# A change to a kernel

A Trainium2 kernel in Tile. Each change is traced through the code before it is run; then its result is given, and at the end why.

## The inputs

From the reference program:

~~~python
D_MODEL = 1024
BATCH = 1
SEQ = 256
DEPTH = 2
N_A = DEPTH // 2
N_B = DEPTH - N_A
N_DENSE = (DEPTH + 1) // 2
N_MOE = DEPTH // 2
CONV_WIDTH = 3
HEAD_DIM = 64
N_HEADS = D_MODEL // (2 * HEAD_DIM)
V_DIM = 2 * HEAD_DIM
D_FF = 256 * ((8 * D_MODEL // 3 + 255) // 256)
N_EXPERTS = 8
TOP_K = 2
D_FF_EXPERT = 7 * D_MODEL // 2
Q_BLOCK = 128
EPS = 1e-6
kernel_name = "yoco_shortconv_diffattn_moe"
_drawn_inputs = setup_inputs
def setup_inputs(seed: int = 0) -> dict:
    key = jax.random.key(seed)
    ks = jax.random.split(key, 24)
    D = D_MODEL
    f32 = jnp.float32
    def nrm(k, shape, scale):
        return jax.random.normal(k, shape, f32) * scale
    def gain(k, shape):
        return 1.0 + 0.02 * jax.random.normal(k, shape, f32)
    kv_width = 2 * N_HEADS * HEAD_DIM + N_HEADS * V_DIM
    return {
        "x": jax.random.normal(ks[0], (BATCH, SEQ, D), f32),
        "ln_mix": gain(ks[1], (DEPTH, D)),
        "ln_ffn": gain(ks[2], (DEPTH, D)),
        "conv_w_in": nrm(ks[3], (N_A, D, 3 * D), D ** -0.5),
        "conv_w": nrm(ks[4], (N_A, CONV_WIDTH, D), CONV_WIDTH ** -0.5),
        "conv_w_out": nrm(ks[5], (N_A, D, D), D ** -0.5),
        "ln_kv": gain(ks[6], (D,)),
        "w_kv": nrm(ks[7], (D, kv_width), D ** -0.5),
        "k_norm": gain(ks[8], (HEAD_DIM,)),
        "attn_w_q": nrm(ks[9], (N_B, D, 2 * N_HEADS * HEAD_DIM), D ** -0.5),
        "q_norm": gain(ks[10], (N_B, HEAD_DIM)),
        "lam_params": nrm(ks[11], (N_B, 4, HEAD_DIM), 0.1),
        "sub_norm": gain(ks[12], (N_B, V_DIM)),
        "attn_w_o": nrm(ks[13], (N_B, N_HEADS * V_DIM, D), (N_HEADS * V_DIM) ** -0.5),
        "ffn_w_gu": nrm(ks[14], (N_DENSE, D, 2 * D_FF), D ** -0.5),
        "ffn_w_down": nrm(ks[15], (N_DENSE, D_FF, D), D_FF ** -0.5),
        "router_w": nrm(ks[16], (N_MOE, D, N_EXPERTS), D ** -0.5),
        "moe_w_gu": nrm(ks[17], (N_MOE, N_EXPERTS, D, 2 * D_FF_EXPERT), D ** -0.5),
        "moe_w_down": nrm(ks[18], (N_MOE, N_EXPERTS, D_FF_EXPERT, D), D_FF_EXPERT ** -0.5),
    }
def setup_inputs(seed=0):
    import zlib
    import numpy as np
    out = dict(_drawn_inputs(seed))
    spreads = {}
    factors = {'ln_kv': 2.851, 'k_norm': 4.676, 'q_norm': 2.86, 'sub_norm': 3.72}
    for name, (base, spread) in spreads.items():
        noise = np.random.default_rng([zlib.crc32(name.encode()), seed]).standard_normal(out[name].shape)
        drawn = base * np.exp(spread * noise) if base else spread * noise
        out[name] = __import__('jax').numpy.asarray(drawn.astype(out[name].dtype))
    for name, factor in factors.items():
        out[name] = (out[name] * factor).astype(out[name].dtype)
    return out
~~~

## The kernel

This version passes the check below. Parts that the changes do not touch are left out, as marked.

~~~python
import math
from contextlib import ExitStack
from functools import partial
import concourse.bass as bass
import concourse.tile as tile
from concourse import mybir
from concourse._compat import with_exitstack
from concourse.masks import make_identity
F32 = mybir.dt.float32
F32R = mybir.dt.float32r
I32 = mybir.dt.int32
AF = mybir.ActivationFunctionType
ALU = mybir.AluOpType
AX = mybir.AxisListType
PSUM = bass.MemoryType.PSUM
P = 128
EPS = 1e-6
# ... lines 18 to 24 stand in the diff
TURNS = [0, 5, 1, 2, 3, 4, 6, 7]
LIGHT = 5
CONV = [6, 7, 10, 13]
ATTENTION = [
    0, 4, 7, 15, 9, 19.01, 21.01, 27.01, 26, 26.01, 27, 32.01, 32, 34, 39, 41, 42, 44, 49, 46, 46.01, 54, 55, 75.03,
    68, 40, 53.02, 52, 70, 56, 63.01, 56.01, 64, 66.02, 72.01, 71, 75.02, 75.04, 75.05, 75.06, 76, 81.02, 86, 90.01,
    89, 98, 72, 81.01, 92.01, 100, 76.01, 83, 82.01, 93, 92, 98.01, 96.01, 103, 103.01, 105.01, 105, 118, 10, 10.01,
# ... lines 32 to 40 left out
def trunk(ctx: ExitStack, tc: tile.TileContext, x, ln_mix, ln_ffn, conv_w_in, conv_w, conv_w_out,
# ... lines 42 to 44 left out
    D = x.shape[2]
    KD = D // P
    NT = x.shape[1] // P
    NE = moe_w_gu.shape[1]
    FE = moe_w_down.shape[2]
    F = ffn_w_down.shape[1]
    PE, ACT, DVE = mybir.EngineType.PE, mybir.EngineType.Activation, mybir.EngineType.DVE
    LAM_INIT = 0.8 - 0.6 * math.exp(-0.3)
    assert NT == 2 and KD == 8
    const = ctx.enter_context(tc.tile_pool(name="const", bufs=1))
    small = ctx.enter_context(tc.tile_pool(name="small", bufs=4))
# ... lines 56 to 58 left out
    hTp = ctx.enter_context(tc.tile_pool(name="hT", bufs=3))
    pairs = ctx.enter_context(tc.tile_pool(name="pairs", bufs=PAIRS))
    rooms = ctx.enter_context(tc.tile_pool(name="rooms", bufs=ROOMS))
    n_ = [0]
    def nm(s):
        n_[0] += 1
        return f"{s}_{n_[0]}"
    def room(*dims, dt=F32, pool=rooms):
        t = pool.tile([P, 2048], F32, tag="raw", name=nm("room"))
        t = t.bitcast(dt) if dt is not F32 else t
        names = "abc"[:len(dims)]
        spec = f"p ({' '.join(names)}) -> p {' '.join(names)}"
        return t[:, :math.prod(dims)].rearrange(spec, **dict(zip(names, dims)))
# ... lines 72 to 79 left out
    def load(src, pieces=1, pool=None):
        if not isinstance(src, tuple):
            m = src.shape[1] // 2
            src = (src[:, :m], src[:, m:])
        got = []
        for part in src:
# ... lines 86 to 98 left out
    def quarter(v, g, place):
        n, b = len(v), v[0].shape[1]
        hi, lo = place()
        got = [tuple(i[:, j * b:(j + 1) * b] for i in (hi, lo)) for j in range(n)]
# ... lines 103 to 125 left out
    def halves(v, g=None, fine=False, pool=()):
        got = []
# ... lines 128 to 150 left out
    def rows(acc, aT, w, first, last, outer="all", f0=0, at=(), cuts=CUTS):
# ... lines 152 to 166 left out
    xs = [const.tile([P, D], F32, tag=f"x{t}", name=f"x{t}") for t in range(NT)]
# ... lines 168 to 182 left out
    for i, src in ((0, k_norm), (1, q_norm[0])):
# ... lines 184 to 188 left out
    ident = const.tile([P, P], F32, tag="ident", name="ident")
# ... lines 190 to 192 left out
    def turned(rows_, name):
        n = rows_.shape[0]
        got = const.tile([P, n], F32, tag=name, name=name)
# ... lines 196 to 200 left out
    for _ in range(WARM):
# ... lines 202 to 209 left out
        nc.vector.tensor_reduce(ls, lpm, axis=AX.X, op=ALU.add)
# ... lines 211 to 215 left out
    def rstd_of(ss, n, scale, pre=None):
        r = small.tile([P, 16], F32, tag="rstd", name=nm("rstd"), bufs=6)[:, :n]
# ... lines 218 to 220 left out
        nc.gpsimd.tensor_scalar(r, ss, scale, EPS, op0=ALU.mult, op1=ALU.add)
# ... lines 222 to 229 left out
        nc.scalar.activation(hi, ps, AF.Copy, scale=g)
# ... lines 231 to 235 left out
    def new_T():
        return tuple(hTp.tile([P, KD, P], F32R, tag="hT" + i, name=nm("hT" + i)) for i in "hl")
    def untransposed(t):
        return t.rearrange("p k n -> p (k n)")
# ... lines 240 to 244 left out
    class Norm:
        def __init__(self):
            self.hT, self.r = {}, {}
        def half(self, t, b, acc=None):
# ... lines 249 to 252 left out
            pt = bank3()
# ... lines 254 to 259 left out
        def turn(self, t, b, acc=None):
            def run():
                with tc.high_priority():
                    self.half(t, b, acc)
            return run
# ... lines 265 to 275 left out
    nc.sync.dma_start(lp, bass.AP(tensor=lam_params.tensor, offset=lam_params.offset, ap=[[0, P], [64, 4], [1, 64]]))
# ... lines 277 to 280 left out
    def in_tile(c0, at=(), v=None):
# ... lines 282 to 284 left out
    def to_T(src, dst):
        pt = bank3()
# ... lines 287 to 305 left out
    def scaled(ps, i):
        got = [bc_[:, i, t] for t in range(NT)]
# ... lines 308 to 310 left out
    at = [(CONV[0], N.turn(1, 0)), (CONV[1], N.turn(1, 1)), (CONV[2], N.rms(0)), (CONV[3], N.rms(1))]
# ... lines 312 to 325 left out
        at = [(3, conv(h, 0, u)), (6, conv(h, 1, u))]
# ... lines 327 to 333 left out
    def glu_T(a, n, ah, al):
        m = n // P
        pt = bank3()
        for k in range(m):
            nc.tensor.transpose(pt[:, k], a[:, k * P:(k + 1) * P], ident)
        ah, al = (i.rearrange("p (k n) -> p k n", n=P) for i in (ah, al))
# ... lines 340 to 344 left out
    groups = [(f, min(512, F - f)) for f in range(0, F, 512)]
    groups.insert(1, groups.pop())
    pend = None
    for gi, (f, n) in enumerate(groups):
# ... lines 349 to 357 left out
        for t in range(NT):
            a = act_[:, 2 * (gi % 2) + t]
            nc.scalar.activation(a[:, :n], pg[t][:, :n], AF.Silu, scale=N.r[t])
            act.append(a)
        pu = [bank() for _ in range(NT)]
        cols(pu, N.of, halves(load(col_src(ffn_w_gu[0], F + f, n)), g_ffn0))
        for t in range(NT):
            nc.vector.scalar_tensor_tensor(act[t][:, :n], pu[t][:, :n], N.r[t], act[t][:, :n],
                                           op0=ALU.mult, op1=ALU.mult)
        aT = []
        def turn_act(n=n, act=act, aT=aT, gi=gi):
            for t in range(NT):
                aT.append(glu_T(act[t], n, aT_[gi % 2][:, t, 0], aT_[gi % 2][:, t, 1]))
        if pend:
            rows(acc, pend[0], halves(load(row_src(ffn_w_down[0], pend[1], pend[2]))), gi == 1, False,
# ... lines 373 to 377 left out
    rows(acc, pend[0], halves(load(row_src(ffn_w_down[0], pend[1], pend[2]))), False, True, "hh",
         at=[(10, N2.turn(0, 0, acc)), (12, N2.turn(0, 1, acc))])
    N = N2
    places[:] = [[in_split] * 4]
    local = ctx.enter_context(tc.tile_pool(name="local", bufs=2, reuse_waits="tile"))
    misc = room(2, 1024)
    heads = [room(2, 4, NT * P, dt=F32R) for _ in range(3)]
    weights = [None, room(4, 2, NT * P)]
# ... lines 386 to 394 stand in the diff
    class Normed:
        def __init__(self, ps, groups, width, pre):
            self.ps, self.groups, self.width = ps, groups, width
            sq_[0] += 1
            sq = misc[:, 0, sq_[0] % 2 * 512:sq_[0] % 2 * 512 + 512]
            nc.scalar.activation(sq, ps, AF.Square)
            ss = small.tile([P, 8], F32, tag="gss", name=nm("gss"))[:, :groups]
            nc.vector.tensor_reduce(ss, sq.rearrange("p (g w) -> p g w", w=width), axis=AX.X, op=ALU.add)
            self.r = rstd_of(ss, groups, 1.0 / width, pre)
        def scale(self):
            g, w = self.groups, self.width
            self.kn = local.tile([P, 512], F32, tag="act", name=nm("kn"))
            nc.vector.tensor_tensor(self.kn.rearrange("p (g w) -> p g w", w=w),
                                    self.ps.rearrange("p (g w) -> p g w", w=w),
                                    self.r[:, :, None].to_broadcast([P, g, w]), op=ALU.mult)
        def turn(self, g, hi, lo):
            pt = bank3()
            for k in range(4):
                nc.tensor.transpose(pt[:, k], self.kn[:, k * P:(k + 1) * P], ident)
            evac_by(hi, lo, pt, g)
    class Heads:
        def __init__(self, ps, g, room):
            self.ps, self.g, self.n = ps, g, {}
            self.h, self.l = room[:, 0], room[:, 1]
        def norm(self, t):
            def run():
                self.n[t] = Normed(self.ps[t], 8, 64, N.r[t].to_broadcast([P, 8]))
            return run
        def scale(self, t):
            return lambda: self.n[t].scale()
        def turn(self, t):
            s = slice(t * P, (t + 1) * P)
            return lambda: self.n[t].turn(self.g, self.h[:, :, s], self.l[:, :, s])
    def value(ps, t, room):
        return lambda: evac_by(room[:, 2 * t], room[:, 2 * t + 1], ps[t], N.r[t])
    class Softmax:
        def __init__(self, q, k, t):
            self.q, self.k, self.t, self.nk = q, k, t, (t + 1) * P
            self.mx = small.tile([P, 8], F32, tag="mx", name=nm("mx"))
            self.sm = {}
        def scores(self, h0, n):
            q, k, nk = self.q, self.k, self.nk
            qs = slice(self.t * P, (self.t + 1) * P)
            def run():
# ... lines 439 to 444 left out
                for h in range(h0, h0 + n):
                    for c in range(2):
                        s = weights[self.t][:, h, c]
                        nc.vector.tensor_tensor_reduce(
                            out=s, in0=ps[c][:, (h - h0) * nk:(h - h0 + 1) * nk], in1=mask[:, 2 * P - nk:],
                            scale=1.0, scalar=-3.0e38, op0=ALU.add, op1=ALU.max,
# ... lines 451 to 474 left out
        def turn(self):
            n = self.t + 1
            self.ph, self.pl = probs[self.t][:, 0], probs[self.t][:, 1]
            for b in range(n):
                pt = bank3()
                for j in range(4):
                    h, kb = divmod(4 * b + j, n)
                    nc.tensor.transpose(pt[:, j], self.sm[h, 0][:, kb * P:(kb + 1) * P], ident)
                evac(self.ph[:, 4 * b:4 * b + 4], self.pl[:, 4 * b:4 * b + 4], pt)
    mixed = {}
    def mix(sm, v, i):
        def run():
            n = sm.t + 1
            po = bank()
# ... lines 489 to 501 left out
    src = [(w_kv, 0, g_kv), (wq, 0, g_mix1), (w_kv, 512, g_kv), (wq, 512, g_mix1), (w_kv, D, g_kv),
# ... lines 503 to 509 left out
    oT = [new_T() for _ in range(NT)]
    def part(i, j, f):
        return lambda: w_[i][j][f]()
    events = (
        N.turn(1, 0, acc), N.turn(1, 1, acc), N.rms(0), N.rms(1),
        k0.norm(0), k0.norm(1), k0.scale(0), k0.turn(0), k0.scale(1), k0.turn(1),
        q0.norm(0), q0.norm(1), q0.scale(0), q0.turn(0), q0.scale(1), q0.turn(1),
        s00.scores(0, 4), s00.join, s00.combine, s01.scores(0, 2), s01.scores(2, 2), s01.join, s01.combine,
        s00.turn, s01.turn,
        k1.norm(0), k1.norm(1), k1.scale(0), k1.turn(0), k1.scale(1), k1.turn(1),
        q1.norm(0), q1.norm(1), q1.scale(0), q1.turn(0), q1.scale(1), q1.turn(1),
        s10.scores(0, 4), s10.join, s10.combine, s11.scores(0, 2), s11.scores(2, 2), s11.join, s11.combine,
        s10.turn, s11.turn,
# ... lines 523 to 525 left out
        *(part(i, j, f) for i in range(1, 8) for j in range(4) for f in (1, 2)))
# ... lines 527 to 530 left out
                if 16 * i <= p < 16 * i + 16]
    def of_(i):
        return [p for q in w_[i] for p in q[0]]
    chunks = [(f, min(1024, FE - f)) for f in range(0, FE, 1024)]
    ring, ahead = [0], []
    def new_room():
        i = ORDER[ring[0] % len(ORDER)]
# ... lines 538 to 543 stand in the diff
        src = w.rearrange("(k p) (two n) -> k p two n", p=P, two=2)[:, :, :, f:f + n]
        if n == 1024:
            return [[src[k][:, i] for i in range(2)] for k in range(KD)], [src[k] for k in range(KD)]
        return [[src[k + i] for i in range(2)] for k in range(0, KD, 2)], [None] * (KD // 2)
    def down_rooms(w, f, n):
        src = w[f:f + n].rearrange("(r i p) n -> r p i n", p=P, i=2)
        return [[src[r][:, i] for i in range(2)] for r in range(n // 256)], [src[r] for r in range(n // 256)]
    def load_room(parts, both):
        halves_, whole = new_room()
        if both is not None and whole is not None:
            nc.sync.dma_start(whole, both)
        else:
            for h, src in zip(halves_, parts):
                nc.sync.dma_start(h.rearrange("p (a b) -> p a b", a=src.shape[1]) if len(src.shape) == 3 else h, src)
        return halves_
# ... lines 559 to 572 stand in the diff
    numbers = {}
    def weights_of(e):
        if e == 0:
            return moe_w_gu[0, 0], moe_w_down[0, 0]
        return tuple(w[0, bass.ds(numbers[e], 1)].rearrange("o d n -> (o d) n") for w in (moe_w_gu, moe_w_down))
    def all_rooms():
        late_ = []
        for e in range(NE):
            for g, d in expert_rooms(*weights_of(e), e == NE - 1):
# ... lines 582 to 584 left out
        yield from late_
    srcs = all_rooms()
    def fetch(n):
        for _ in range(n):
            ahead.append(load_room(*next(srcs)))
    def next_room():
# ... lines 591 to 599 stand in the diff
    nc.gpsimd.affine_select(tri, ones, pattern=[[1, P]], compare_op=ALU.is_ge, fill=0.0, base=-1,
                            channel_multiplier=-1)
    lower = local.tile([P, NE, NE], F32, tag="lower", name="lower", bufs=1)
    nc.gpsimd.memset(lower, 1.0)
    nc.gpsimd.affine_select(lower, lower, pattern=[[1, NE], [-1, NE]], compare_op=ALU.is_ge, fill=0.0,
                            base=-1, channel_multiplier=0)
    hh = [untransposed(i) for i in new_T()]
    hl = room(NT, D, dt=F32R)
    hl = [hl[:, t] for t in range(NT)]
    hf = [untransposed(i).bitcast(F32) for i in new_T()]
    posm = local.tile([P, NT, NE], F32, tag="posm", name="posm", bufs=1)
    gate = local.tile([P, NT, NE], F32, tag="gate", name="gate", bufs=1)
    class Route:
        def __init__(self, t):
            self.t, self.xg = t, {}
            self.hf = hf[t].rearrange("p (k n) -> p k n", n=P)
# ... lines 616 to 621 stand in the diff
            nc.vector.tensor_mul(self.xg[b], xs[self.t][:, s], g_row[b])
        def high(self, b):
            s = slice(b * 512, b * 512 + 512)
            nc.scalar.activation(hh[self.t][:, s], self.xg[b], AF.Copy)
        def low(self, b):
            s = slice(b * 512, b * 512 + 512)
            nc.vector.tensor_sub(hl[self.t][:, s], self.xg[b], hh[self.t][:, s].bitcast(F32))
        def turn(self, b):
            self.pt = bank3()
            for k in range(4):
                nc.tensor.transpose(self.pt[:, k], xs[self.t][:, (4 * b + k) * P:(4 * b + k + 1) * P], ident)
        def turned(self, b):
            nc.scalar.activation(self.hf[:, 4 * b:4 * b + 4], self.pt, AF.Copy)
        def rms(self):
            for b in range(2):
                nc.scalar.activation(hf[0][:, :512], xs[self.t][:, b * 512:b * 512 + 512], AF.Square,
# ... lines 638 to 643 stand in the diff
            for k in range(4 * b, 4 * b + 4):
                nc.tensor.matmul(self.pl[:, :NE], self.hf[:, k], wr[:, k], start=k == 0, stop=k == KD - 1)
        def choose(self):
            self.lg = pl = small.tile([P, NE], F32, tag="lg", name=nm("lg"))
            nc.vector.tensor_copy(pl, self.pl[:, :NE])
            other = pl[:, None, :].to_broadcast([P, NE, NE])
            own = pl[:, :, None].to_broadcast([P, NE, NE])
            gt = small.tile([P, NE, NE], F32, tag="gt", name=nm("gt"), bufs=2)
            nc.vector.tensor_tensor(gt, other, own, op=ALU.is_gt)
            eq = small.tile([P, NE, NE], F32, tag="eq", name=nm("eq"), bufs=2)
            nc.vector.tensor_tensor(eq, other, own, op=ALU.is_equal)
# ... lines 655 to 657 left out
            nc.vector.tensor_reduce(rank, gt, axis=AX.X, op=ALU.add)
            self.sel = local.tile([P, NE], F32, tag=f"sel{self.t}", name=nm("sel"), bufs=1)
            nc.vector.tensor_scalar(self.sel, rank, 2.0, None, op0=ALU.is_lt)
        def place(self):
            pp = bank()
            for t in range(self.t + 1):
                nc.tensor.matmul(pp[:, :NE], tri if t == self.t else ones, way[t].sel, start=t == 0, stop=t == self.t)
            self.pp = pp
        def placed(self):
            pp = self.pp
            nc.vector.scalar_tensor_tensor(posm[:, self.t], pp[:, :NE], 1.0, self.sel, op0=ALU.add, op1=ALU.mult)
        def gates(self):
            nc.vector.tensor_scalar(self.lg, self.lg, self.rstd, None, op0=ALU.mult)
            mx = small.tile([P, 1], F32, tag="lmx", name=nm("lmx"))
            nc.vector.tensor_reduce(mx, self.lg, axis=AX.X, op=ALU.max, negate=True)
            self.e = small.tile([P, NE], F32, tag="e", name=nm("e"))
            nc.scalar.activation(self.e, self.lg, AF.Exp, bias=mx)
        def gated(self):
# ... lines 676 to 678 left out
            nc.vector.tensor_reduce(es, e, axis=AX.X, op=ALU.add)
            nc.vector.reciprocal(es, es)
            nc.vector.tensor_scalar(gate[:, self.t], e, es, None, op0=ALU.mult)
    way = [Route(t) for t in range(NT)]
    class Gather:
        def __init__(self, pos, banks=None, at_once=4):
            self.pos, self.banks, self.n = pos, banks, at_once
            self.oh, self.ps = [], {}
            self.xe = xe_[0]
# ... lines 688 to 694 stand in the diff
            if t == 0:
                ps = self.banks[b // n % 2] if self.banks else bank("A")
                self.ps[b] = ps[:, :n * SLOTS].rearrange("p (j s) -> p j s", s=SLOTS)
            for j in range(n):
                for i, part in enumerate((hh[t], hl[t])):
                    nc.tensor.matmul(self.ps[b][:, j], part[:, (b + j) * P:(b + j + 1) * P], self.oh[t][:, :SLOTS],
                                     start=t + i + j == 0, stop=t == NT - 1 and i == 1 and j == n - 1)
        def out(self, b):
            if b // self.n % 2:
# ... lines 704 to 738 stand in the diff
    xe_ = [keep[:, i * KD * SLOTS:(i + 1) * KD * SLOTS].rearrange("p (k s) -> p k s", s=SLOTS) for i in range(2)]
    every = keep[:, 2 * KD * SLOTS:2 * KD * SLOTS + GROUPS * P].rearrange("p (g n) -> p g n", n=P)
    twice = keep[:, 15 * P:]
    acc2 = accs()
    with tc.manual_schedule(engines={PE, ACT, DVE}):
        W0, W1 = way
        g0 = Gather(pos_of(0), at_once=AT_ONCE)
# ... lines 746 to 751 left out
        g_row = [local.tile([P, 512], F32, tag="a" + i, name=nm("g_row"), bufs=1) for i in "hl"]
        for b in range(2):
            nc.sync.dma_start(g_row[b], bass.AP(tensor=ln_ffn.tensor, offset=ln_ffn[1].offset + b * 512,
                                                ap=[[0, P], [1, 512]]))
        fetch(12)
        rows(acc2, oT, of_(6), True, False, "hk", 0, at(6))
        def warm(n):
            pw = bank()
            for _ in range(3 if n == 0 else 0):
                nc.tensor.transpose(pw[:, :P], ident, ident)
            for _ in range(n):
                nc.tensor.matmul(pw, hh[0][:, :P], hh[0][:, :512], start=True, stop=True)
        events += sorted(zip(ROUTE, (
            *(partial(f, b) for w in way for f in (w.residual, w.gain, w.high, w.low, w.turn, w.turned, w.products)
              for b in range(2)),
            *(f for w in way for f in (w.rms, w.choose, w.place, w.placed, w.gates, w.gated)),
            *(partial(g0.one_hot, t) for t in range(NT)),
            *(partial(g0.products, b, t) for t in range(NT) for b in range(0, KD, AT_ONCE)),
            *(partial(g0.out, b) for b in range(0, KD, AT_ONCE)),
            *(partial(warm, n) for n in N_WARM))),
            key=lambda e: e[0])
        rows(acc2, oT, of_(7), False, True, "kh", 4, at(7))
        run_at(at(8), 0)
    gu_ = [bank("A") for _ in range(GROUPS)]
    misc_ = [bank("A"), bank("B")]
    acc_ = [bank("B") for _ in range(GROUPS)]
    for g in range(GROUPS):
        nc.gpsimd.tensor_copy(every[:, g].rearrange("p (j s) -> p j s", s=GROUP),
                              ident[:, None, g * GROUP:(g + 1) * GROUP].to_broadcast([P, P // GROUP, GROUP]))
    a_ = [local.tile([P, 512], F32, tag="a" + i, name=nm("a" + i), bufs=1) for i in "hl"]
    aT_e = local.tile([P, 4, GROUPS, 64], F32, tag="aTe", name="aTe", bufs=1)
    H = P // 2
    y_ = untransposed(hTp.tile([P, KD, P], F32R, tag="hTh", name=nm("y"))).bitcast(F32)
    nc.gpsimd.memset(y_[SLOTS:], 0.0)
    nc.gpsimd.memset(a_[1][H:], 0.0)
    def a_of(g):
# ... lines 788 to 797 stand in the diff
            for _ in range(8 * n // 1024):
                r = rooms_of()
                run_at(at, i)
                i += 1
                for k in ([i - 1] if n == 1024 else [2 * i - 2, 2 * i - 1]):
                    for g in self.groups:
                        x = self.xe[:, k, g * GROUP:(g + 1) * GROUP]
                        for j in range(4):
                            if n == 1024:
                                w = r[j // 2][:, j % 2 * h:j % 2 * h + h]
                            else:
                                w = r[k % 2][:, j * h:j * h + h]
                            nc.tensor.matmul(gu_[g][32 * j:32 * j + 32, :h], x, w, start=k == 0, stop=k == KD - 1)
        def act(self, n):
# ... lines 812 to 819 stand in the diff
            w = P * ((len(self.groups) + 1) // 2)
            for b in range(0, m, 2):
                ps = misc_[b // 2].rearrange("p (c s) -> p c s", c=2)
                for c in range(2):
                    for i in range(w // P):
                        nc.tensor.transpose(ps[:, c, i * P:(i + 1) * P], a_[i][:, (b + c) * P:(b + c + 1) * P], ident)
            for b in range(0, m, 2):
                ps = misc_[b // 2].rearrange("p (c s) -> p c s", c=2)
                w = H * len(self.groups)
                dst = aT_e[:, b:b + 2].rearrange("p c g s -> p c (g s)")[:, :, :w]
                if b:
# ... lines 831 to 845 stand in the diff
                r = rooms_of()
                for g in self.groups:
                    for j in range(4):
                        b, c = divmod(2 * i + j % 2, m)
                        nc.tensor.matmul(acc_[g][32 * j:32 * j + 32], aT_e[:, c, g, b * GROUP:(b + 1) * GROUP],
                                         r[j % 2][:, j // 2 * 512:j // 2 * 512 + 512],
                                         start=first and i == 0, stop=last and i == m - 1)
        def take(self, h):
            c = slice(h * 512, h * 512 + 512)
            if h == 0:
                self.y = [untransposed(i) for i in new_T()]
            yh, yl = self.y
            if len(self.groups) < GROUPS:
                for g in self.groups:
                    s, ps = slice(H * g, H * g + H), acc_[g][H * h:H * h + H]
                    evac(yh[s, c], yl[s, c], ps)
                return
            for g in self.groups:
                to = y_[g * GROUP:(g + 1) * GROUP, c]
                nc.scalar.activation(to, acc_[g][64 * h:64 * h + 32], AF.Copy)
                nc.vector.tensor_add(to, acc_[g][64 * h + 32:64 * h + 64], to)
            evac(yh[:, c], yl[:, c], y_[:, c])
        def add(self, h, t):
# ... lines 869 to 876 stand in the diff
            queue.dma_start(out[0, t * P:(t + 1) * P, c:c + n], xs[t][:, c:c + n])
    def groups_of(e):
        return GROUPS if e < 0 or TURNS[e] < LIGHT else GROUPS - 1
    def experts(todo, slots, rooms_of, gates, late=None):
        seq = [(e, i) for e in todo for i in range(len(chunks))]
        pend, later, ex = None, [], {}
        for e, i in seq:
# ... lines 884 to 890 stand in the diff
            if pend:
                pe, pi = pend
                ex[pe].down(chunks[pi][1], rooms_of, pi == 0, pi == len(chunks) - 1)
                if pi == len(chunks) - 1:
                    x = ex.pop(pe)
                    x.take(0)
                    x.take(1)
                    later += [partial(x.add, h, t) for h in range(2) for t in range(NT)]
            elif late:
# ... lines 900 to 916 stand in the diff
    room_for = small.tile([P, NE], F32, tag="roomfor", name="room_for", bufs=1)
    by_turn = [small.tile([P, 2, NE], F32, tag=f"byturn{t}", name=f"by_turn{t}", bufs=1) for t in range(NT)]
    def late():
        pc = misc_[0]
        for t in range(NT):
            nc.tensor.matmul(pc[:, :NE], ones, way[t].sel, start=t == 0, stop=t == NT - 1)
# ... lines 923 to 927 left out
        other = key[:, None, :].to_broadcast([P, NE, NE])
        own = key[:, :, None].to_broadcast([P, NE, NE])
        gt = small.tile([P, NE, NE], F32, tag="gt", name=nm("gt"), bufs=2)
        nc.vector.tensor_tensor(gt, other, own, op=ALU.is_gt)
        eq = small.tile([P, NE, NE], F32, tag="eq", name=nm("eq"), bufs=2)
        nc.vector.tensor_tensor(eq, other, own, op=ALU.is_equal)
# ... lines 934 to 936 left out
        nc.vector.tensor_reduce(rank, gt, axis=AX.X, op=ALU.add)
        light = small.tile([P, NE], F32, tag="light", name="light", bufs=1)
        nc.vector.tensor_scalar(light, rank, LIGHT - 0.5, float(GROUP), op0=ALU.is_gt, op1=ALU.mult)
        nc.vector.tensor_scalar(room_for, light, -1.0, float(SLOTS), op0=ALU.mult, op1=ALU.add)
        nc.vector.tensor_add(cnt, cnt, light)
        most = small.tile([P, 1], F32, tag="most", name="most", bufs=1)
        nc.vector.tensor_reduce(most, cnt, axis=AX.X, op=ALU.max)
# ... lines 944 to 947 left out
        def in_turn(to, of):
            p = small.tile([P, NE, NE], F32, tag="gt", name=nm("gt"), bufs=2)
            nc.vector.tensor_tensor(p, whose, of[:, None, :].to_broadcast([P, NE, NE]), op=ALU.mult)
            nc.vector.tensor_reduce(to, p, axis=AX.X, op=ALU.add)
        number = small.tile([P, NE], F32, tag="number", name="number", bufs=1)
        in_turn(number, iota[:, :NE])
        nc.vector.tensor_scalar(number, number, -1.0, None, op0=ALU.add)
        nc.vector.tensor_copy(number_i, number)
        for t in range(NT):
            in_turn(by_turn[t][:, 0], posm[:, t])
            in_turn(by_turn[t][:, 1], gate[:, t])
        for e in range(1, NE):
            numbers[e] = nc.values_load(number_i[:1, e:e + 1], engines=(mybir.EngineType.SP,), min_val=0, max_val=NE - 1)
    with tc.manual_schedule(engines={PE, ACT, DVE}):
        slots[0] = g0
        experts(range(NE), slots, next_room, lambda e: [by_turn[t][:, 1, e:e + 1] for t in range(NT)], late)
    n_most = nc.values_load(most_i[:1, :1], min_val=0, max_val=NT * P)
    with tc.If(n_most > SLOTS):
        for more in range(0, NT * P - (GROUPS - 1) * GROUP, SLOTS):
            ctr = small.tile([P, 1], F32, tag="ctr", name=nm("ctr"), bufs=1)
            nc.vector.memset(ctr, 1.0)
            with tc.For_i(0, NE, 1) as i:
                me = small.tile([P, NE], F32, tag="me", name=nm("me"), bufs=1)
                nc.vector.tensor_scalar(me, iota[:, :NE], ctr, None, op0=ALU.is_equal)
                nc.vector.tensor_scalar(ctr, ctr, 1.0, None, op0=ALU.add)
                after = small.tile([P, NT, NE], F32, tag="after", name=nm("after"), bufs=1)
                nc.vector.scalar_tensor_tensor(after, posm, -float(more), room_for[:, None, :].to_broadcast([P, NT, NE]),
                                               op0=ALU.add, op1=ALU.subtract)
                pg_ = small.tile([P, 2, NT, NE], F32, tag="pg", name=nm("pg_"), bufs=1)
                for j, src in enumerate((after, gate)):
                    nc.vector.tensor_tensor(pg_[:, j], src, me[:, None, :].to_broadcast([P, NT, NE]), op=ALU.mult)
                one = small.tile([P, 2, NT], F32, tag="one", name=nm("one"), bufs=1)
                nc.vector.tensor_reduce(one, pg_, axis=AX.X, op=ALU.add)
# ... lines 981 to 991 stand in the diff
_OUTS = [((1, 256, 1024), 'float32')]
def kernel(**inputs):
    import numpy as _np
    import concourse.bacc as _bacc
    import concourse.tile as _tile
    from concourse import mybir as _mybir
# ... lines 998 to 1000 left out
    for name in _INS:
        a = _np.ascontiguousarray(inputs[name])
        arrays[f"in_{name}_dram"] = a
        args.append(nc.dram_tensor(f"in_{name}_dram", a.shape, _mybir.dt.from_np(a.dtype), kind="ExternalInput").ap())
    for i, (shape, dtype) in enumerate(_OUTS):
        dt = _mybir.dt.from_np(_np.dtype(dtype))
        args.append(nc.dram_tensor(f"out_{i}_dram", shape, dt, kind="ExternalOutput").ap())
# ... lines 1008 to 1010 left out
    got = tuple(r.results[0][f"out_{i}_dram"] for i in range(len(_OUTS)))
    return got[0]
~~~

## The check

Each version is built for the chip and then run in the instruction-level simulator with its race detector on. The run must end, and the outputs must be finite and agree with the reference within bounds. A version can fail by a data race, a semaphore race, a deadlock, NaN or inf, wrong values, a read of memory that it has not written, or a refusal by the build. The simulator fills memory that was never written with NaN and refuses most reads of bytes that still belong to an earlier tile. Tile gives a tile its slot at its first write; tiles of one tag take their slots in the order in which the code first writes them, while other ready work may be reordered; a deadlock over slots is found when the kernel is built.

## Change 1, to the kernel above

~~~diff
--- before.py
+++ after.py
@@ -18,7 +18,7 @@
 NEG = -1e30
 CUTS = [(0, 512), (512, 512)]
 SPLIT, RAW, ROOMS, PAIRS = 4, 5, 7, 5
-ORDER = "BBYYYXXXBBXXBYYSSSS"
+ORDER = "BBYYYXXXBBXXBYYSSSSXH"
 WARM, N_WARM = 14, (0, 2, 2, 4)
 GROUP, GROUPS, AT_ONCE = 32, 3, 2
 SLOTS = GROUP * GROUPS
@@ -386,9 +386,10 @@
     probs = [None, room(2, 8, P, dt=F32R)]
     values = [room(4, 512, dt=F32R, pool=pairs) for _ in range(2)]
     weights[0] = misc[:, 1].rearrange("p (h c n) -> p h c n", h=4, c=2)
-    probs[0] = room(2, 4, P, dt=F32R)
+    shared = room(2, 1024)
+    probs[0] = shared.bitcast(F32R)[:, 0].rearrange("p (i h n) -> p i h n", i=2, h=4)
     sq_ = [0]
-    mask = local.tile([P, 2 * P], F32, tag="mask", name="mask", bufs=1)
+    mask = shared[:, 1, :2 * P]
     nc.gpsimd.memset(mask, 0.0)
     nc.gpsimd.affine_select(mask[:, P:], mask[:, P:], pattern=[[-1, P]], compare_op=ALU.is_ge,
                             fill=NEG, base=0, channel_multiplier=1)
@@ -538,6 +539,8 @@
         ring[0] += 1
         if i == "S":
             return [split.tile([P, 1024], F32R, tag=j, name=nm(j)).bitcast(F32) for j in ("hi", "lo")], None
+        if i == "H":
+            return [untransposed(t).bitcast(F32) for t in new_T()], None
         whole = room(2, 1024, pool={"X": rooms, "Y": pairs, "B": rawp}[i])
         return [whole[:, j] for j in range(2)], whole
     def gate_up_rooms(w, f, n):
@@ -559,14 +562,12 @@
     def expert_rooms(gu, down, last):
         todo = [(list(zip(*gate_up_rooms(gu, f, n))), list(zip(*down_rooms(down, f, n)))) for f, n in chunks]
         if last:
-            f, n = chunks[-1]
-            src = down[f:f + n].rearrange("(i j p) n -> i p j n", p=P, j=2)
-            todo[-1] = todo[-1][0], [([src[i][:, :, h * 512:h * 512 + 512] for i in range(2)], None) for h in range(2)]
+            todo[-1] = todo[-1][0], [(parts, None) for parts, _ in todo[-1][1]]
         return todo
     def in_order(experts_):
         got, late_ = [], []
         for gu, down in experts_:
-            for g, d in expert_rooms(gu, down, True):
+            for g, d in expert_rooms(gu, down, False):
                 got += g + late_
                 late_ = d
         return got + late_
@@ -591,9 +592,15 @@
         if not ahead:
             fetch(1)
         return ahead.pop(0)
-    iota = local.tile([P, P], F32, tag="iota", name="iota", bufs=1)
-    nc.gpsimd.iota(iota, pattern=[[1, P]], base=1, channel_multiplier=0,
+    iota = local.tile([P, NT * P], F32, tag="iota", name="iota", bufs=1)
+    nc.gpsimd.iota(iota, pattern=[[1, NT * P]], base=1, channel_multiplier=0,
                    allow_small_or_imprecise_dtypes=True)
+    info = [small.tile([P, 2], F32, tag=f"info{t}", name=f"info{t}", bufs=1) for t in range(NT)]
+    for t in range(NT):
+        nc.gpsimd.iota(info[t][:, :1], pattern=[[1, 1]], base=t * P + 1, channel_multiplier=1,
+                       allow_small_or_imprecise_dtypes=True)
+    dram = ctx.enter_context(tc.tile_pool(name="dram", bufs=1, space=bass.MemoryType.DRAM))
+    before = dram.tile([NT * P, D], F32, name="before")
     ones = local.tile([P, P], F32, tag="ones", name="ones", bufs=1)
     nc.gpsimd.memset(ones, 1.0)
     tri = local.tile([P, P], F32, tag="tri", name="tri", bufs=1)
@@ -616,6 +623,8 @@
             self.ss = small.tile([P, 2], F32, tag="ss2", name=nm("ss"))
         def residual(self, b):
             residual(acc2, self.t, b)
+            if b:
+                nc.sync.dma_start(before[self.t * P:self.t * P + P], xs[self.t])
         def gain(self, b):
             s = slice(b * 512, b * 512 + 512)
             self.xg[b] = local.tile([P, 512], F32, tag="act", name=nm("xg"))
@@ -638,6 +647,7 @@
                                      accum_out=self.ss[:, b:b + 1])
             nc.gpsimd.tensor_tensor(self.ss[:, 0:1], self.ss[:, 0:1], self.ss[:, 1:2], op=ALU.add)
             self.rstd = rstd_of(self.ss[:, 0:1], 1, 1.0 / D)
+            nc.gpsimd.tensor_copy(info[self.t][:, 1:], self.rstd)
         def products(self, b):
             if b == 0:
                 self.pl = bank()
@@ -688,7 +698,7 @@
             xe_.append(xe_.pop(0))
         def one_hot(self, t):
             o = local.tile([P, P], F32R, tag="oh", name=nm("oh"))
-            nc.vector.tensor_scalar(o, iota, self.pos[t], None, op0=ALU.is_equal)
+            nc.vector.tensor_scalar(o, iota[:, :P], self.pos[t], None, op0=ALU.is_equal)
             self.oh.append(o)
         def products(self, b, t):
             n = self.n
@@ -704,35 +714,73 @@
                 nc.vector.tensor_copy(self.xe[:, b:b + self.n], self.ps[b])
             else:
                 nc.scalar.activation(self.xe[:, b:b + self.n], self.ps[b], AF.Copy)
-        def back(self, pb, groups):
-            back = local.tile([P, NT * P], F32R, tag="back", name=nm("back"))
+        def back(self, pb):
+            self.way = local.tile([P, NT * P], F32R, tag="back", name=nm("back"))
             oh = [o.bitcast(F32) for o in self.oh]
             for t in range(NT):
-                o = oh[t]
-                if len(groups) < GROUPS:
-                    o = twice
-                    nc.vector.tensor_copy(o.rearrange("p (g i s) -> p g i s", g=2, i=2),
-                                          oh[t][:, :H].rearrange("p (g s) -> p g s", g=2)[:, :, None, :]
-                                          .to_broadcast([P, 2, 2, GROUP]))
-                nc.tensor.transpose(pb[:, t * P:(t + 1) * P], o, ident)
-            nc.scalar.activation(back, pb[:, :NT * P], AF.Copy)
+                nc.tensor.transpose(pb[:, t * P:(t + 1) * P], oh[t], ident)
             n = NT * P
             for t in range(NT):
                 nc.tensor.matmul(pb[:, n:n + 1], oh[t], way[t].rstd, start=t == 0, stop=t == NT - 1)
-            own = small.tile([P, 1], F32, tag="own", name=nm("own"))
-            nc.vector.tensor_copy(own, pb[:, n:n + 1])
-            n += 1
+            self.own = small.tile([P, 1], F32, tag="own", name=nm("own"))
+            nc.vector.tensor_copy(self.own, pb[:, n:n + 1])
+            nc.scalar.activation(self.way, pb[:, :NT * P], AF.Copy)
+        def factors(self, pb):
             for g in range(GROUPS):
-                nc.tensor.matmul(pb[:, n + g:n + g + 1], every[:, g], own, start=True, stop=True)
-            r = small.tile([P, GROUPS], F32, tag="re", name=nm("re"))
-            nc.vector.tensor_copy(r, pb[:, n:n + GROUPS])
-            return back, r
-        def steps(self):
-            def some(b):
+                nc.tensor.matmul(pb[:, g:g + 1], every[:, g], self.own, start=True, stop=True)
+            self.r = small.tile([P, GROUPS], F32, tag="re", name=nm("re"))
+            nc.vector.tensor_copy(self.r, pb[:, :GROUPS])
+    class Fetch:
+        r = None
+        def __init__(self, pos, groups):
+            self.pos, self.groups = pos, groups
+            self.xe = xe_[0]
+            xe_.append(xe_.pop(0))
+        def one_hot(self):
+            self.oh = []
+            for t in range(NT):
+                o = local.tile([P, P], F32, tag="oh", name=nm("oh"))
+                nc.vector.tensor_scalar(o, iota[:, :P], self.pos[t], None, op0=ALU.is_equal)
+                self.oh.append(o)
+        def numbers(self):
+            pb = misc_[0]
+            n = 2
+            for t in range(NT):
+                nc.tensor.matmul(pb[:, :n], self.oh[t], info[t], start=t == 0, stop=t == NT - 1)
+            if self.groups < GROUPS:
                 for t in range(NT):
-                    self.products(b, t)
-                self.out(b)
-            return [lambda: [self.one_hot(t) for t in range(NT)], *(partial(some, b) for b in range(0, KD, self.n))]
+                    nc.vector.tensor_copy(twice.rearrange("p (g i s) -> p g i s", g=2, i=2),
+                                          self.oh[t][:, :H].rearrange("p (g s) -> p g s", g=2)[:, :, None, :]
+                                          .to_broadcast([P, 2, 2, GROUP]))
+                    nc.tensor.matmul(pb[:, 2:3], twice, info[t][:, :1], start=t == 0, stop=t == NT - 1)
+                n = 3
+            got = small.tile([P, 4], F32, tag="got", name=nm("got"))
+            nc.vector.tensor_copy(got[:, :n], pb[:, :n])
+            self.got = got
+            number = small.tile([P, 1], I32, tag="tokens", name=nm("tokens"))
+            nc.vector.tensor_scalar(number, got[:, :1], -1.0, 0.0, op0=ALU.add, op1=ALU.max)
+            m = self.groups * GROUP
+            nc.gpsimd.indirect_dma_start(out=rows_[:m], out_offset=None, in_=before[:, :],
+                                         in_offset=bass.IndirectOffsetOnAxis(ap=number[:m, :1], axis=0))
+            self.way = local.tile([P, NT * P], F32R, tag="back", name=nm("back"))
+            nc.vector.tensor_scalar(self.way, iota, got[:, n - 1 if n == 3 else 0:][:, :1], None, op0=ALU.is_equal)
+        def scale(self):
+            m = self.groups * GROUP
+            nc.scalar.activation(rows_[:m], rows_[:m], AF.Copy, scale=self.got[:m, 1:2])
+        def turn(self, b):
+            pt = misc_[b].rearrange("p (k n) -> p k n", n=P)
+            for k in range(4):
+                nc.tensor.transpose(pt[:, k], rows_[:, (4 * b + k) * P:(4 * b + k + 1) * P], ident)
+            for k in range(4):
+                dst, g = self.xe[:, 4 * b + k], g_ffn1[:, 4 * b + k:4 * b + k + 1]
+                if k % 2:
+                    nc.vector.tensor_scalar(dst, pt[:, k, :SLOTS], g, None, op0=ALU.mult)
+                else:
+                    nc.scalar.activation(dst, pt[:, k, :SLOTS], AF.Copy, scale=g)
+        def first_steps(self):
+            return [self.one_hot, self.numbers]
+        def last_steps(self):
+            return [lambda: (self.scale(), self.turn(0)), lambda: self.turn(1)]
     def pos_of(e):
         return [posm[:, t, e:e + 1] for t in range(NT)]
     keep = room(2, 1024).rearrange("p a b -> p (a b)")
@@ -788,10 +836,7 @@
         return a_[g // 2][H * (g % 2):H * (g % 2) + H]
     class Expert:
         def __init__(self, gather, gates, groups):
-            self.xe, self.gates, self.groups = gather.xe, gates, range(groups)
-            self.gather = gather
-        def way_back(self, pb):
-            self.back, self.r = self.gather.back(pb, self.groups)
+            self.gather, self.xe, self.gates, self.groups = gather, gather.xe, gates, range(groups)
         def gate_up(self, n, rooms_of, at=()):
             h = n // 2
             i = 0
@@ -812,8 +857,13 @@
             h = n // 2
             for g in self.groups:
                 s = local.tile([P, 512], F32, tag="act", name=nm("act"))
-                nc.scalar.activation(s[H:, :h], gu_[g][:H, :h], AF.Silu, scale=self.r[:H, g:g + 1])
-                nc.vector.scalar_tensor_tensor(a_of(g)[:, :h], gu_[g][H:, :h], self.r[H:, g:g + 1], s[H:, :h],
+                r = self.gather.r
+                if r is None:
+                    nc.scalar.activation(s[H:, :h], gu_[g][:H, :h], AF.Silu)
+                    nc.vector.tensor_mul(a_of(g)[:, :h], gu_[g][H:, :h], s[H:, :h])
+                    continue
+                nc.scalar.activation(s[H:, :h], gu_[g][:H, :h], AF.Silu, scale=r[:H, g:g + 1])
+                nc.vector.scalar_tensor_tensor(a_of(g)[:, :h], gu_[g][H:, :h], r[H:, g:g + 1], s[H:, :h],
                                                op0=ALU.mult, op1=ALU.mult)
         def turn(self, n):
             m = n // 256
@@ -831,15 +881,30 @@
                     nc.vector.tensor_copy(dst, ps[:, :, :w])
                 else:
                     nc.scalar.activation(dst, ps[:, :, :w], AF.Copy)
-        def down_half(self, h, n, rooms_of):
-            m = n // 128
-            r = rooms_of()
-            for i in range(m):
-                for g in self.groups:
-                    j = 2 * h + (i + g) % 2
-                    b, c = divmod(i, m // 2)
-                    nc.tensor.matmul(acc_[g][32 * j:32 * j + 32], aT_e[:, c, g, b * GROUP:(b + 1) * GROUP],
-                                     r[i // 2][:, i % 2 * 512:i % 2 * 512 + 512], start=False, stop=i >= m - 2)
+        def down_last(self, n, rooms_of):
+            m = n // 256
+            for i in range(2 * m):
+                if i % 2 == 0:
+                    r = rooms_of()
+                b, c = divmod(i, m)
+                for h in range(2):
+                    for g in self.groups:
+                        j = 2 * h + (i + g) % 2
+                        nc.tensor.matmul(acc_[g][32 * j:32 * j + 32], aT_e[:, c, g, b * GROUP:(b + 1) * GROUP],
+                                         r[i % 2][:, h * 512:h * 512 + 512], start=False, stop=i >= 2 * m - 2)
+        def take_last(self):
+            y = untransposed(new_T()[0]).bitcast(F32)
+            for h in range(2):
+                c = slice(h * 512, h * 512 + 512)
+                nc.scalar.activation(y[:H, c], acc_[0][H * h:H * h + H], AF.Copy)
+                nc.vector.tensor_copy(y[H:, c], acc_[1][H * h:H * h + H])
+            for h in range(2):
+                c = slice(h * 512, h * 512 + 512)
+                for t in range(NT):
+                    po = (misc_ + gu_)[2 * h + t]
+                    nc.tensor.matmul(po, self.gather.way.bitcast(F32)[:, t * P:(t + 1) * P], y[:, c], start=True, stop=True)
+                    nc.vector.scalar_tensor_tensor(xs[t][:, c], po, self.gates[t], xs[t][:, c], op0=ALU.mult, op1=ALU.add)
+                store(h * 512, 512)
         def down(self, n, rooms_of, first, last):
             m = n // 256
             for i in range(m):
@@ -869,8 +934,10 @@
             po = misc_[t]
             s = slice(h * 512, h * 512 + 512)
             for i, part in enumerate(self.y):
-                nc.tensor.matmul(po, self.back[:, t * P:(t + 1) * P], part[:, s], start=i == 0, stop=i == 1)
+                nc.tensor.matmul(po, self.gather.way[:, t * P:(t + 1) * P], part[:, s], start=i == 0, stop=i == 1)
             nc.vector.scalar_tensor_tensor(xs[t][:, s], po, self.gates[t], xs[t][:, s], op0=ALU.mult, op1=ALU.add)
+    rows_ = untransposed(hTp.tile([P, KD, P], F32R, tag="hTl", name=nm("rows"))).bitcast(F32)
+    nc.gpsimd.memset(rows_[SLOTS:], 0.0)
     def store(c=0, n=D):
         for t in range(NT):
             queue = nc.scalar if t and c + n == D else nc.sync
@@ -884,7 +951,13 @@
             n = chunks[i][1]
             if i == 0:
                 ex[e] = Expert(slots.pop(e), gates(e), groups_of(e))
-                later.append(lambda x=ex[e]: x.way_back(misc_[0]))
+                if e == 0:
+                    later += [lambda: None, lambda: g0.back(misc_[1]), lambda: None, lambda: g0.factors(misc_[0])]
+            if i == (1 if e == 0 else 0) and 0 <= e < NE - 1:
+                slots[e + 1] = Fetch([by_turn[t][:, 0, e + 1:e + 2] for t in range(NT)], groups_of(e + 1))
+                later += slots[e + 1].first_steps()
+            if i == 2 and 0 <= e < NE - 1:
+                later += slots[e + 1].last_steps()
             at = [(2 + j, later.pop(0)) for j in range(min(5, len(later)))] if n == 1024 else []
             ex[e].gate_up(n, rooms_of, at)
             ex[e].act(n)
@@ -900,17 +973,16 @@
                 late()
             ex[e].turn(n)
             pend = e, i
-            if i == 1 and e >= 0 and e < NE - 1:
-                slots[e + 1] = Gather([by_turn[t][:, 0, e + 1:e + 2] for t in range(NT)], misc_)
-                later += slots[e + 1].steps()
         x, n = ex.pop(pend[0]), chunks[-1][1]
+        if late:
+            x.down_last(n, rooms_of)
+            x.take_last()
+            return
+        x.down(n, rooms_of, False, True)
         for h in range(2):
-            x.down_half(h, n, rooms_of)
             x.take(h)
-        for h in range(2):
             for t in range(NT):
                 x.add(h, t)
-            store(h * 512, 512)
     slots = {}
     most_i = small.tile([P, 1], I32, tag="mosti", name="most_i", bufs=1)
     number_i = small.tile([P, NE], I32, tag="numberi", name="number_i", bufs=1)
@@ -981,11 +1053,12 @@
                 gu, down = (w[0, bass.ds(i, 1)].rearrange("o d n -> (o d) n") for w in (moe_w_gu, moe_w_down))
                 todo = in_order([(gu, down)])
                 slots = {}
-                slots[-1] = Gather([one[:, 0, t:t + 1] for t in range(NT)], misc_)
-                for step in slots[-1].steps():
+                slots[-1] = Fetch([one[:, 0, t:t + 1] for t in range(NT)], GROUPS)
+                for step in slots[-1].first_steps() + slots[-1].last_steps():
                     step()
                 experts([-1], slots, lambda: load_room(*todo.pop(0)),
                         lambda e: [one[:, 1, t:t + 1] for t in range(NT)])
+        store()
 _INS = ['x', 'ln_mix', 'ln_ffn', 'conv_w_in', 'conv_w', 'conv_w_out', 'ln_kv', 'w_kv', 'k_norm', 'attn_w_q',
         'q_norm', 'lam_params', 'sub_norm', 'attn_w_o', 'ffn_w_gu', 'ffn_w_down', 'router_w', 'moe_w_gu',
         'moe_w_down']
~~~

### Trace

1. Hunks in order.
- `ORDER` gains "X" and "H" (19 to 21 entries).
- `probs[0]` and `mask` share one "raw" room, `shared`.
- `new_room` draws "H" from `new_T()` (tags hTh and hTl, `bufs=3`).
- The last down weights now load as row rooms, and `in_order` passes `False`.
- `iota` widens to 256 columns. `info[t]` [P,2] and a DRAM tile `before` [256,1024] are new.
- `residual` stores `xs` to `before`, and `rms` copies `rstd` into `info`.
- `Gather.back` is split into `back` and `factors`. The new class `Fetch` gathers token rows by indirect DMA into `rows_`.
- `Expert` drops `way_back`, and `act` gains a branch for `r is None`.
- `down_last` and `take_last` replace `down_half`.
- `add` reads `gather.way`. `rows_` (tag hTl) is created with a memset.
- The `experts` schedule changes, and the overflow branch uses `Fetch` and ends with `store()`.

2. `shared`: is the room count or a slice wrong? `room(2, 4, P)` took one raw slot and `shared` takes one raw slot. `probs[0]` is `[:, 0]`, 1024 columns as 2×4×128, and `mask` is `[:, 1, :256]`. They are disjoint. The mask's memset precedes its select as before, and nothing overlaps it.

3. "H" rooms: can the three slots per tag lock? `y_` pins one hTh slot and `rows_` one hTl slot, so two rotate. An expert uses 8+8+8+4 gate-up rooms and 4+4+4+2 down rooms, 42 in all, so two H rooms per expert, 21 apart. `fetch(12)` is the largest printed prefetch. With one H room loaded ahead and one `self.y` live between `take` and the last `add`, two slots suffice. The initial fetches inside left-out lines are not visible, so the exact ring position is open, but no cycle appears in what is printed.

4. Row rooms at the end: the last chunk is 512 long, so `down_rooms` gives 2 rooms of two [P,1024] halves. In `down_last`, m = 2 and i runs 0 to 3, with a room fetched at i = 0 and 2. At i = 3, `b, c = 1, 1` and half `r[1]` is source rows 384 to 511. That matches `b, c = divmod(2*i + j%2, m)` in `down`. The indices agree.

5. Expert 0's scale: is `g0.r` set before `act`? `later` holds four entries at e = 0, i = 0, and `at` places them at steps 2, 3, 4 and 5 of a gate-up with eight rooms. `g0.back(misc_[1])` runs at step 3 and `g0.factors(misc_[0])` at step 5. `factors` writes `self.r`, and `act` follows `gate_up`. The line `ex[e].gate_up(n, rooms_of, at)` before `ex[e].act(n)` closes it.

6. `before` and `info`: who writes them first? `residual(b=1)` stores `xs[t]` after both halves. `info[t][:, :1]` comes from iota with values 1 to 128 or 129 to 256, and column 1 from `rms`. Both precede any `Fetch`. A one-hot row without a match gives 0, and `add -1, max 0` gives index 0, which is in bounds. The source and destination of the indirect DMA are both F32, issued from GpSimd, which the Trainium skill's DMA page names for indirect transfers.

7. `numbers()` in PSUM: `pb[:, :2]` is one group over t = 0, 1. Then `pb[:, 2:3]` opens with `start` in the same bank. By the Trainium skill's PSUM page a first matmul clears bits and not data, and the first group is complete by then, so columns 0 and 1 stay. The copy of `pb[:, :n]` with n = 3 reads only written columns.

8. `rows_`: which partitions are written before the first transpose? The writers are:
- `nc.gpsimd.memset(rows_[SLOTS:], 0.0)`, with SLOTS = 32·3 = 96, so partitions 96 to 127;
- `indirect_dma_start(out=rows_[:m], ...)` with `m = self.groups * GROUP`;
- `scale`, in place on `rows_[:m]`.

The reader is `nc.tensor.transpose(pt[:, k], rows_[:, ...], ident)` in `turn`, over all 128 partitions.

9. First trip: `slots[1] = Fetch(..., groups_of(1))`, queued while e = 0, i = 1. `groups_of(1)` tests `TURNS[1] < LIGHT`. `TURNS` begins `[0, 5, ...]` and LIGHT is 5, so 5 < 5 is false and the result is GROUPS − 1 = 2. Thus m = 64. The gather writes partitions 0 to 63 and the memset wrote 96 to 127. Partitions 64 to 95 of `rows_` have no write under this tile.

10. Could another line cover them? Every other printed use of `rows_` in the trunk is inside `Fetch`; the parameter of `turned(rows_, name)` is a separate name. The left-out lines of `late()` are unchanged from a version in which this tile did not exist. The first heavy fetch, e = 2 with `TURNS[2] = 1`, would write 96 rows, but its steps are queued from e = 1, after `slots[1].last_steps()`, which are queued at e = 0, i = 2. No write arrives in time.

11. What does the read meet? `rows_` is one of three hTl slots, and earlier `new_T` calls (`oT`, `hh`, `hf`) have used that tag, so the bytes in 64 to 95 belong to an earlier tile or were never written. The simulator refuses most such reads. Were it let through, the transpose would carry whatever lies there into columns 64 to 95 of its output.

12. Middle and last trips: e = 2 to 5 have turns 1 to 4, with 96 rows, all covered. For e = 6 and 7, m = 64 again, but 64 to 95 then hold stale finite rows. The overflow loop passes GROUPS, so 96 rows. Only e = 1 meets the hole.

13. `take_last`: e = 7 has two groups. `y[:H]` and `y[H:]` cover 128 partitions, and `way` for a light expert comes from `twice`, whose 128 columns match the doubled rows. `po` uses four banks of `misc_ + gu_`. The shapes fit.

14. Weighing: no build refusal or certain ordering fault shows. A lock over hTh and hTl slots is only possible, through unseen prefetch lines. The read of `rows_[64:96]` at expert position 1 is on the path of every run and every schedule. The forecast is a refused read of memory not written by its tile, with NaN as the less likely name for the same hole.

Verdict before the run: it reads memory that it has not written, or goes out of bounds (chance of passing: 5 in 100).

### Result

The version deadlocked.

~~~text
DeadlockException: Deadlock detected!
Tile back_662_4734 (needed by I-4735, InstTensorScalarPtr from kernel.py::766) is waiting for a slot of tag 'back' of pool 'local' (bufs=2); all of that tag's slots are held by back_590_3882, back_608_4146.
If the tiles on a line above must be live at the same time, raise bufs= for their tag or give some of them another tag.
  line 1081, in kernel: with _tile.TileContext(nc, schedule_with_timeline_sim=True) as tc:
~~~

## Trying a fix

The message says that `back_662_4734`, written in `numbers`, finds both slots of tag `back` held by `back_590_3882` and `back_608_4146`, by the order likely those of experts 0 and 1. At e = 1, i = 0 the new schedule queues expert 2's `numbers` inside `gate_up`. Expert 0's `add` calls, which read its `way`, are appended only after that `gate_up` and run at i = 1. The in-order engines therefore never reach the release. The early write of `way` in `numbers` is the fault. The repair must place it after those four adds; `scale`, queued at i = 2, does so, adds no slot and leaves the gather early. Steps 8 to 10 hold: `rows_[64:96]` is unwritten at e = 1, and the memset is made to start at H.

~~~diff
--- before.py
+++ after.py
@@ -763,7 +763,8 @@
             nc.gpsimd.indirect_dma_start(out=rows_[:m], out_offset=None, in_=before[:, :],
                                          in_offset=bass.IndirectOffsetOnAxis(ap=number[:m, :1], axis=0))
+        def scale(self):
+            c = 2 if self.groups < GROUPS else 0
             self.way = local.tile([P, NT * P], F32R, tag="back", name=nm("back"))
-            nc.vector.tensor_scalar(self.way, iota, got[:, n - 1 if n == 3 else 0:][:, :1], None, op0=ALU.is_equal)
-        def scale(self):
+            nc.vector.tensor_scalar(self.way, iota, self.got[:, c:c + 1], None, op0=ALU.is_equal)
             m = self.groups * GROUP
             nc.scalar.activation(rows_[:m], rows_[:m], AF.Copy, scale=self.got[:m, 1:2])
@@ -938,5 +939,5 @@
             nc.vector.scalar_tensor_tensor(xs[t][:, s], po, self.gates[t], xs[t][:, s], op0=ALU.mult, op1=ALU.add)
     rows_ = untransposed(hTp.tile([P, KD, P], F32R, tag="hTl", name=nm("rows"))).bitcast(F32)
-    nc.gpsimd.memset(rows_[SLOTS:], 0.0)
+    nc.gpsimd.memset(rows_[H:], 0.0)
     def store(c=0, n=D):
         for t in range(NT):
~~~

At i = 1 at most five queued steps run, enough for the four adds, so the older `way` is released before `scale` writes the third. Two `back` slots then suffice, and no space is added. The memset covers partitions 64 to 127, and a heavy gather overwrites 64 to 95 later in order. The remaining risk is another slot cycle or a fault beyond the old stop, with hTh and hTl rotating through H rooms; recounting finds no such cycle. Chance of passing: 77 in 100.

The patched version was refused by the build.

~~~text
DOES NOT COMPILE: [INTERNAL_ERROR] [NCC_INLA001] Unhandled exception with message: === BIR verification failed ===
Reason: Instruction output is consumed by FP32r matmult I-3202 but is not rounded to FP32r
Instruction: I-2358
Opcode: TensorScalarAffineSelect
Instruction Source: (TensorScalarAffineSelect: I-2358)Source Kernel "kernel:"File "kernel.py",line 394
Output index: 0
Argument AP:
Access Pattern: [[2048,128],[1,128]]
Offset: 1152
Memory Location: {room_315_2356}@SB<0,187680>(128x8192)#Internal DebugInfo: <room_315_2356||[128, 2048]>
[cut]
~~~

### A second try, on top of the first

The first fault is gone: no deadlock is reported, and the build now reaches a check that the deadlock had hidden. The message names the mask's `affine_select` at line 394, writing 128 columns at offset 1152 of `room_315_2356`. In `shared`, `mask[:, P:]` starts at 1024 + 128 = 1152. The change put the mask in one location with `probs[0]`, an F32R view of columns 0 to 1023. The bytes are disjoint, yet the refusal ties the mask's F32 write to FP32r matmult I-3202, likely a reader of `probs[0]`. The repair must round every write to that location. Building the mask in F32-only `misc` and copying it through an F32R view does so and allocates nothing, whereas a local mask with a tag of its own costs 1 KiB per partition. The message is cut in its stack.

~~~diff
--- before.py
+++ after.py
@@ -391,7 +391,9 @@
     sq_ = [0]
     mask = shared[:, 1, :2 * P]
-    nc.gpsimd.memset(mask, 0.0)
-    nc.gpsimd.affine_select(mask[:, P:], mask[:, P:], pattern=[[-1, P]], compare_op=ALU.is_ge,
+    drawn = misc[:, 0, :2 * P]
+    nc.gpsimd.memset(drawn, 0.0)
+    nc.gpsimd.affine_select(drawn[:, P:], drawn[:, P:], pattern=[[-1, P]], compare_op=ALU.is_ge,
                             fill=NEG, base=0, channel_multiplier=1)
+    nc.scalar.activation(shared.bitcast(F32R)[:, 1, :2 * P], drawn, AF.Copy)
     class Normed:
         def __init__(self, ps, groups, width, pre):
~~~

All writes to `shared` now leave ScalarE or `evac` as F32R, a form that the kernel already uses. Rounding keeps 0 exact and moves -1e30 only slightly, which still masks. The first `sq` write overlaps `drawn` and waits for the copy. No tile is added, though `misc` takes its slot earlier than before. The risks are a new slot order among the seven rooms and a numeric or memory fault that the build had not yet let the simulator reach. Chance of passing: 77 in 100.

The patched version passed the check.

The run confirms the two moves together; the patched version was not run on a chip. The patch cures both faults and gives up the early `way` comparison. The copy of the mask changes no byte of `probs[0]`; it only satisfies the build's check of the shared location. No printed run shows a need for the wider memset of `rows_`. "The repair must place it after those four adds" is too strict: as the message says, a third `back` slot would do too, if it fits. "The first `sq` write overlaps `drawn`" is false: it starts at column 512. "Must round every write" is too strict as well: separate tiles, as before the change, satisfy the check.

## Why change 1 failed

One slot per live tile of a tag is the rule that the deadlock message states. Under `manual_schedule(engines={PE, ACT, DVE})` a first write on a listed engine may not wait for a release that needs later work on that engine. Before the change `way_back` allocated `back` at i = 0 of its own expert, so only two were live.

The second rule comes from the build: what an instruction such as this `affine_select` writes and an FP32r matmult consumes has to be written as FP32r, and disjoint columns of one tile did not satisfy that check. Before the change `probs[0]` and `mask` were separate tiles.

On a chip. The build stops while the instructions are being ordered, so no program exists and nothing reaches a chip.

The trace in hindsight. No step counted tag "back". Step 13 checked only the shape of `way`, and step 14 looked for a lock only in hTh and hTl. The lines `later += slots[e + 1].first_steps()` and `later += [partial(x.add, h, t) ...]`, set beside `bufs=2` of `local`, give the count. Step 2 asked whether the slices of `shared` overlap, not which dtypes write the tile. Step 14's statement that no build refusal or certain ordering fault shows was therefore false on both counts.

The arithmetic of steps 8 and 9 holds: `TURNS[1]` is 5, so m = 64, and no printed write covers `rows_[64:96]` before the transpose. The verdict built on it was wrong, since the build stopped at the deadlock. A refusal at the read in step 11 does not follow from the check's rule, which speaks of most reads of bytes of an earlier tile, not of all.

To carry over. When a change moves a tile's first write earlier in a manually ordered schedule, list that tile and the tiles of its tag still awaiting queued readers at the new point, and compare the count with `bufs`. When it merges two tiles into one, compare the dtypes of their writes as well as their columns.
